# A change to a kernel

A Trainium2 kernel in Tile. Each change is traced through the code before it is run; then its result is given, and at the end why.

## The inputs

From the reference program:

~~~python
D_MODEL = 1024
BATCH = 1
SEQ = 2048
DEPTH = 2
DEC_BATCH = 8
DEC_SEQ = 4
PAST_LEN = 4096
PAGE_SIZE = 128
N_MIXERS = 2
N_ATTN_LAYERS = (DEPTH + N_MIXERS - 1) // N_MIXERS
N_RWKV_LAYERS = DEPTH // N_MIXERS
N_META = 16
RMS_EPS = 1e-6
A_HEADS = 16
A_KV_HEADS = 4
A_GROUP = A_HEADS // A_KV_HEADS
A_HEAD_DIM = 64
A_WIDTH = A_HEADS * A_HEAD_DIM
A_KV_WIDTH = A_KV_HEADS * A_HEAD_DIM
WINDOW = 128
BLOCK = 128
N_BUCKETS = 32
MAX_DISTANCE = 128
R_HEAD_DIM = 64
R_HEADS = D_MODEL // R_HEAD_DIM
R_WIDTH = R_HEADS * R_HEAD_DIM
DECAY_LORA = 64
ICLR_LORA = 64
GN_EPS = 64e-5
N_SHIFT_MIX = 6
kernel_name = "hybrid_swa_sink_rwkv7_step"
_drawn_inputs = setup_inputs
def setup_inputs(seed: int = 0) -> dict:
    key = jax.random.key(seed)
    ks = jax.random.split(key, 32)
    nrm = jax.random.normal
    f32 = jnp.float32
    NA, NR = N_ATTN_LAYERS, N_RWKV_LAYERS
    return {
        "x_prompt": nrm(ks[0], (BATCH, SEQ, D_MODEL), f32),
        "x_sample": nrm(ks[1], (DEC_BATCH, DEC_SEQ, D_MODEL), f32),
        "cache_win_k": nrm(ks[2], (NA, DEC_BATCH, min(WINDOW, PAST_LEN), A_KV_HEADS, A_HEAD_DIM), f32),
        "cache_win_v": nrm(ks[3], (NA, DEC_BATCH, min(WINDOW, PAST_LEN), A_KV_HEADS, A_HEAD_DIM), f32),
        "state_wkv": 0.3 * nrm(ks[4], (NR, DEC_BATCH, R_HEADS, R_HEAD_DIM, R_HEAD_DIM), f32),
        "state_shift": nrm(ks[5], (NR, DEC_BATCH, D_MODEL), f32),
        "meta_tokens": nrm(ks[6], (N_META, D_MODEL), f32),
        "rel_bias_table": 0.5 * nrm(ks[7], (N_BUCKETS, A_HEADS), f32),
        "norm_gain": 1.0 + 0.05 * nrm(ks[8], (DEPTH, D_MODEL), f32),
        "final_gain": 1.0 + 0.05 * nrm(ks[9], (D_MODEL,), f32),
        "attn_w_in": nrm(ks[10], (NA, D_MODEL, 2 * A_WIDTH + 2 * A_KV_WIDTH), f32) * D_MODEL ** -0.5,
        "attn_sinks": 0.5 * nrm(ks[11], (NA, A_HEADS), f32),
        "attn_w_out": nrm(ks[12], (NA, A_WIDTH, D_MODEL), f32) * A_WIDTH ** -0.5,
        "rwkv_mu": jax.random.uniform(ks[13], (NR, N_SHIFT_MIX, D_MODEL), f32),
        "rwkv_w_in": nrm(ks[14], (NR, 4, D_MODEL, R_WIDTH), f32) * D_MODEL ** -0.5,
        "rwkv_w0": -1.0 + 0.5 * nrm(ks[15], (NR, R_WIDTH), f32),
        "rwkv_w1": nrm(ks[16], (NR, D_MODEL, DECAY_LORA), f32) * D_MODEL ** -0.5,
        "rwkv_w2": 0.5 * nrm(ks[17], (NR, DECAY_LORA, R_WIDTH), f32) * DECAY_LORA ** -0.5,
        "rwkv_a0": 0.5 * nrm(ks[18], (NR, R_WIDTH), f32),
        "rwkv_a1": nrm(ks[19], (NR, D_MODEL, ICLR_LORA), f32) * D_MODEL ** -0.5,
        "rwkv_a2": 0.5 * nrm(ks[20], (NR, ICLR_LORA, R_WIDTH), f32) * ICLR_LORA ** -0.5,
        "rwkv_k_k": 0.85 + 0.05 * nrm(ks[21], (NR, R_WIDTH), f32),
        "rwkv_k_a": 1.0 + 0.05 * nrm(ks[22], (NR, R_WIDTH), f32),
        "rwkv_r_k": 0.1 * nrm(ks[23], (NR, R_HEADS, R_HEAD_DIM), f32),
        "rwkv_ln_gamma": 1.0 + 0.05 * nrm(ks[24], (NR, R_WIDTH), f32),
        "rwkv_ln_beta": 0.02 * nrm(ks[25], (NR, R_WIDTH), f32),
        "rwkv_w_out": nrm(ks[26], (NR, R_WIDTH, D_MODEL), f32) * R_WIDTH ** -0.5,
    }
def setup_inputs(seed=0):
    import zlib
    import numpy as np
    out = dict(_drawn_inputs(seed))
    spreads = {}
    factors = {'attn_sinks': 8.0, 'rwkv_k_k': 4.482, 'rwkv_ln_gamma': 2.707, 'rwkv_ln_beta': 6.633}
    for name, (base, spread) in spreads.items():
        noise = np.random.default_rng([zlib.crc32(name.encode()), seed]).standard_normal(out[name].shape)
        drawn = base * np.exp(spread * noise) if base else spread * noise
        out[name] = __import__('jax').numpy.asarray(drawn.astype(out[name].dtype))
    for name, factor in factors.items():
        out[name] = (out[name] * factor).astype(out[name].dtype)
    return out
~~~

## The kernel

This version passes the check below. Parts that the changes do not touch are left out, as marked.

~~~python
import math
from contextlib import ExitStack
import numpy as np
import concourse.bass as bass
import concourse.tile as tile
from concourse import mybir
from concourse._compat import with_exitstack
F32 = mybir.dt.float32
F16 = mybir.dt.float16
I32 = mybir.dt.int32
AF = mybir.ActivationFunctionType
ALU = mybir.AluOpType
# ... lines 13 to 15 left out
P = 128
D = 1024
KC = 8
NB = 8
# ... lines 20 to 24 left out
def tile_hybrid_step(ctx: ExitStack, tc: tile.TileContext, a, o, c):
    nc = tc.nc
    v_, s_, g_, t_ = nc.vector, nc.scalar, nc.gpsimd, nc.tensor
# ... lines 28 to 36 left out
        v_.scalar_tensor_tensor(out=out, in0=in0, scalar=scalar, in1=in1, op0=op0, op1=op1)
# ... lines 38 to 41 left out
    dramr = ctx.enter_context(tc.tile_pool(name="dramr", bufs=3, space=DRAM))
# ... lines 43 to 45 left out
    g_.memset(mhalf, -0.5)
# ... lines 47 to 57 left out
    def scratch(name, shape, dt=F32):
        return [dram.tile(shape(t), dt, name=f"{name}_{t}") for t in range(NT + 1)]
    y0_d = scratch("y0", lambda t: [P, 2, KC, ntok(t)], F16)
    h1_d = scratch("h1", lambda t: [ntok(t), D])
    v_d = scratch("v", lambda t: [ntok(t), 2, 512])
    def per_block(name, shape, dt=F32):
        return [dram.tile(shape(width[b]), dt, name=f"{name}_{b}") for b in range(len(blocks))]
# ... lines 65 to 74 left out
    def rms_scale(pool, x, n, junk):
# ... lines 76 to 78 left out
        g_.tensor_scalar(out=ms[:n], in0=ssq[:n], scalar1=1.0 / D, scalar2=1e-6, op0=ALU.mult, op1=ALU.add)
        rs = pool.tile([P, 1], F32, name="rs", bufs=2)
        tt(g_, rs[:n], ms[:n], mhalf[:n, 0:1], ALU.pow)
# ... lines 82 to 95 left out
    def dense_steps(ps, w, x):
        for kc in range(KC):
# ... lines 98 to 100 left out
            yield 0.64
    def load_block(wpool, stg, tag, pieces, shape, name, gain=None, wtag=None, late=False, **kw):
# ... lines 103 to 106 left out
        if gain is not None:
            stt(st, st, WSC, gain.broadcast_to([P] + shape), ALU.mult, ALU.mult)
            split(w[:, :, 0, :], w[:, :, 1, :], st)
        else:
# ... lines 111 to 113 left out
            else:
                act(st, st, scale=WSC)
                tt(g_, w[:, :, 1, :], st, w[:, :, 0, :], ALU.subtract)
# ... lines 117 to 121 left out
    w2h_d = dram.tile([P, 2, D], F16, name="w2h_d")
    w2l_d = dram.tile([66, 2, D], F16, name="w2l_d")
    def lora_factors(pool, tag):
        for q, (wn, bn) in enumerate((("rwkv_w2", "rwkv_w0"), ("rwkv_a2", "rwkv_a0"))):
            st = pool.tile([P, D], F32, name="w2st", tag=tag)
            dma(st[0:64], a[wn][0])
            dma(st[64:65], a[bn])
            sp = pool.tile([65, 2, D], F16, name="w2sp", tag=tag)
# ... lines 130 to 136 left out
        ch, kp = i // 4, i % 4
# ... lines 138 to 153 left out
    ws = wsx.enter_context(tc.tile_pool(name="ws", bufs=1, reuse_waits="tile"))
    with ExitStack() as ph:
        cs = ph.enter_context(tc.tile_pool(name="c0", bufs=1))
        wk = ph.enter_context(tc.tile_pool(name="wk0", bufs=1))
        pd = ph.enter_context(tc.tile_pool(name="pd0", bufs=2, space=PSUM))
        pa = ph.enter_context(tc.tile_pool(name="pa0", bufs=1, space=PSUM))
        big = ph.enter_context(tc.tile_pool(name="big0", bufs=4))
# ... lines 161 to 163 left out
        def load_x(t):
            n = ntok(t)
            x = big.tile([P, D], F32, name="x", tag="big")
            if t == 0:
                g_.memset(x[0:32], 0.0)
# ... lines 169 to 173 left out
        def prep(b):
            nb = width[b]
            xp = wk.tile([P, 2, KC, nb], F16, name="xp", tag="xp", bufs=1)
            for t in blocks[b]:
                n, off = ntok(t), place[t][1]
                x = load_x(t)
                xn = big.tile([P, D], F32, name="xn", tag="big")
# ... lines 181 to 222 left out
        v_.tensor_scalar(out=sinks, in0=sinks, scalar1=8.0, scalar2=None, op0=ALU.mult)
# ... lines 224 to 275 left out
        def softmax(s, rows, nh, w, sk):
            mx = wk.tile([P, 16], F32, name="mx", bufs=3)
            v_.tensor_reduce(out=mx[:rows, :nh], in_=s, axis=AX.X, op=ALU.max)
# ... lines 279 to 281 left out
            es = wk.tile([P, 16], F32, name="es", bufs=3)
            tt(v_, es[:rows, :nh], sk, mx[:rows, :nh], ALU.subtract)
            act(es[:rows, :nh], es[:rows, :nh], AF.Exp, scale=0.125)
# ... lines 285 to 287 left out
            tt(v_, sm[:rows, :nh], sm[:rows, :nh], es[:rows, :nh], ALU.add)
            v_.reciprocal(out=sm[:rows, :nh], in_=sm[:rows, :nh])
            tt(v_, s, s, sm[:rows, :nh].unsqueeze(2).broadcast_to([rows, nh, w]), ALU.mult)
        def store_y(t, y):
            n = ntok(t)
            yp = wk.tile([P, 2, KC, n], F16, name="yp", tag="yp", bufs=1)
            split(yp[:, 0], yp[:, 1], y)
            dma(y0_d[t], yp)
        def attend(t, kpair, koff, kprev, poff, vt, vprev, qp, gT, off):
            for gi in range(2):
                oT = pa.tile([P, 4, P], F32, name="oT", tag="oT", bufs=1)
                for half in range(2):
# ... lines 300 to 313 left out
                    tt(g_, ss, ss, bias[:, 4 * kv:4 * kv + 4, :], ALU.add)
# ... lines 315 to 349 left out
        def sample_attend(y0):
            sS = smp.tile([P, NB, 160], F32, name="sS")
            nmask = smp.tile([P, NB, 32], F32, name="nmask")
# ... lines 353 to 356 left out
            g_.memset(brow, 0.0)
            ssink = smp.tile([P, 1], F32, name="ssink")
            g_.memset(ssink, 0.0)
# ... lines 360 to 364 left out
            v_.tensor_copy(out=sS[:, :, 0:128], in_=cm[:, None, :].broadcast_to([P, NB, 128]))
            v_.tensor_copy(out=sS[:, :, 128:160], in_=nmask)
            for b in range(NB):
                nv = sS[:, b, 128 + 4 * b:132 + 4 * b]
                tt(v_, nv, nv, brow[:, 0:4], ALU.add)
            qS = smp.tile([P, NB, KC, 4], F32, name="qS")
# ... lines 371 to 381 left out
            for b in range(NB):
                dma(o["new_k_s"][0, b].rearrange("s h d -> s (h d)")[124:128, :], kts[4 * b:4 * b + 4])
                dma(o["new_v_s"][0, b].rearrange("s h d -> s (h d)")[124:128, :], vs0[4 * b:4 * b + 4])
            for b in range(NB):
# ... lines 386 to 400 left out
            softmax(sS, P, NB, 160, ssink[:, 0:1].broadcast_to([P, NB]))
            os_ = pa.tile([P, 8, 32], F32, name="oT", tag="oT", bufs=1)
            for b in range(NB):
# ... lines 404 to 418 left out
        smp = sx.enter_context(tc.tile_pool(name="smp", bufs=1))
# ... lines 420 to 422 left out
        for b in range(nblk):
# ... lines 424 to 426 left out
            else:
                w_o = [load_block(ws, big, "big", out_rows(kp, ch), [2, 512], f"wo{ch}{kp}", None, f"ws{ch * 4 + kp}", late=True) for ch in range(2) for kp in range(4)]
                w_r = [load_block(ws, big, "big", [(whole, rw[0][:, :, i * P:(i + 1) * P])], [KC, P], f"wr{i}", None,
                                  f"ws{8 + i}", late=True) for i in range(8)]
            if b == 0:
# ... lines 432 to 439 left out
                g_.memset(kprev, 0.0)
                v_.tensor_copy(out=kprev[:, :, :, 112:128], in_=kp[:, :, :, 16:32])
                vprev = smp.tile([P, 256], F32, name="vprev0")
                g_.memset(vprev, 0.0)
# ... lines 444 to 466 left out
        v_.tensor_copy(out=kt_o.rearrange("p (i c) -> p i c", i=2), in_=ktm[:, 0:2, :])
# ... lines 468 to 471 left out
    wp = wpx.enter_context(tc.tile_pool(name="w1", bufs=1, reuse_waits="tile"))
# ... lines 473 to 494 left out
    def load_consts():
# ... lines 496 to 499 left out
        w2h = wp.tile([P, 2, D], F16, name="w2h")
        dma(w2h, w2h_d)
        w2l = wp.tile([66, 2, D], F16, name="w2l")
        dma(w2l, w2l_d)
        k_k = vec("k_k", "rwkv_k_k")
        v_.tensor_scalar(out=k_k, in0=k_k, scalar1=-1.0, scalar2=None, op0=ALU.mult)
        k_a = vec("k_a", "rwkv_k_a")
        k_b = wp.tile([P, KC, 1], F32, name="k_b")
        v_.tensor_scalar(out=k_b, in0=k_a, scalar1=-0.5, scalar2=1.0, op0=ALU.mult, op1=ALU.add)
        k_h = wp.tile([P, KC, 1], F32, name="k_h")
        v_.tensor_scalar(out=k_h, in0=k_a, scalar1=0.5, scalar2=None, op0=ALU.mult)
# ... lines 511 to 523 left out
        for i in range(2):
            l2 = wp.tile([66, 2, 256], F16, name=f"l2_{i}")
            g_.memset(l2[64:66], 1.0)
# ... lines 527 to 529 left out
    with ExitStack() as ph:
        cs = ph.enter_context(tc.tile_pool(name="c1", bufs=1, reuse_waits="tile"))
        wk = ph.enter_context(tc.tile_pool(name="wk1", bufs=1, reuse_waits="tile"))
        big = ph.enter_context(tc.tile_pool(name="big1", bufs=4, reuse_waits="tile"))
        pd = ph.enter_context(tc.tile_pool(name="pd1", bufs=5, space=PSUM, reuse_waits="tile"))
        pm = ph.enter_context(tc.tile_pool(name="pm1", bufs=2, space=PSUM, reuse_waits="tile"))
        pl = ph.enter_context(tc.tile_pool(name="pl1", bufs=1, space=PSUM, reuse_waits="tile"))
        st_ = {"xlast": None}
        def stage1(b):
# ... lines 539 to 542 left out
            else:
                g_.memset(xn[:, :, 0:1], 0.0)
            for t in blocks[b]:
                n, off = ntok(t), place[t][1]
                yp = wk.tile([P, 2, KC, n], F16, name="yp", tag="yp", bufs=2)
                dma(yp, y0_d[t])
                h = big.tile([P, D], F32, name="h", tag="big")
                if t == 0:
                    g_.memset(h[0:32], 0.0)
# ... lines 552 to 555 left out
                for ch in range(2):
                    ps = pd.tile([P, 512], F32, name="pd", tag="pd")
                    dense_xs(ps[:n], lambda kc, part: w_o[ch * 4 + kc // 2][:, kc % 2, part, :],
                             lambda kc, part: yp[:, part, kc, :])
# ... lines 560 to 562 left out
                xs = big.tile([P, D], F32, name="xs", tag="big")
# ... lines 564 to 578 left out
        def shift_out(src, rows, dst):
            sh = big.tile([8, D], F32, name="sh", tag="big")
# ... lines 581 to 586 left out
        def delta(b, xn):
# ... lines 588 to 590 left out
            if b > 0:
                tt(g_, dx, xn[:, :, 0:nb], xc, ALU.subtract)
            else:
                st = big.tile([8, D], F32, name="sst", tag="big")
# ... lines 595 to 598 left out
                g_.memset(dx[:, :, 0:1], 0.0)
# ... lines 600 to 647 left out
        for b in range(nblk):
# ... lines 649 to 655 left out
            for _ in range(-(-8 // nblk)):
                if loads:
                    loads.pop(0)()
    with ExitStack() as ph:
        wk = ph.enter_context(tc.tile_pool(name="wk2", bufs=1, reuse_waits="tile"))
        wv = ph.enter_context(tc.tile_pool(name="wv", bufs=1, reuse_waits="tile"))
        pd = ph.enter_context(tc.tile_pool(name="pd2", bufs=6, space=PSUM, reuse_waits="tile"))
        pm = ph.enter_context(tc.tile_pool(name="pm2", bufs=2, space=PSUM, reuse_waits="tile"))
        c32 = lambda x: x.rearrange("p g (c j) -> p g c j", j=32)
        XM = 2
        def inputs(b):
# ... lines 667 to 674 left out
            if b > 0:
                tt(g_, dx, xn[:, :, 0:nb], xn[:, :, 1:nb + 1], ALU.subtract)
# ... lines 677 to 679 left out
        def runs(b):
            res = []
            for i, (t, off, n, kind) in enumerate(units):
                if t in blocks[b]:
                    res.append((i, place[t][1] + off, n, kind))
            return res
        def spans(b):
# ... lines 687 to 689 left out
            return [([i], off, n, kind) for i, off, n, kind in rs]
        def scaled(b, i0, ps, span, pes, sq, rkh):
            us, off, n, kind = span
            nch, c0 = n // 32, off // 32
# ... lines 694 to 698 left out
            W = 33 if kind != "s" else 32
            lw = wk.tile([P, 2, nch, W], F32, name="lw", tag="lw", bufs=1)
            aa = wk.tile([P, 2, n], F32, name="aa", tag="aa", bufs=1)
            if kind != "s":
                g_.memset(lw[:, :, :, 0], 0.0)
# ... lines 704 to 706 left out
            g_.tensor_scalar(out=Pt, in0=Pt, scalar1=DECAY, scalar2=DECAY, op0=ALU.mult, op1=ALU.add)
            lwf = lw.rearrange("p g c j -> p (g c j)")
            v_.tensor_tensor_scan(out=lwf, data0=rst0 if kind == "s" else rst[:, :2 * nch * 33], data1=lwf, initial=0.0,
# ... lines 710 to 713 left out
            if kind == "s":
# ... lines 715 to 719 left out
                v_.tensor_copy(out=pes[us[0]][:, gs], in_=lw[:, :, 0, 3:32:4])
            else:
                Pp = lw[:, :, :, 0:32]
                for x, i in enumerate(us):
# ... lines 724 to 726 left out
            tt(g_, kk, k, k_k[:, gs].broadcast_to([P, 2, n]), ALU.mult)
            act(sq[:, :, cols], kk, AF.Square)
            bk = ws.tile([P, 2, nch, 64], F32, name="bko", tag=f"ws{4 + (i0 // 2) % 2}")
            ar = ws.tile([P, nch, 2, 64], F32, name="aro", tag=f"ws{6 + (i0 // 2) % 2}")
# ... lines 731 to 735 left out
            tt(g_, k, aa, k, ALU.mult)
# ... lines 737 to 740 left out
            dma(bk_d[b][:, gs, c0:c0 + nch, :], bk)
            dma(ar_d[b][:, c0:c0 + nch, gs, :], ar)
            tt(g_, rkh[:, :, cols], r, k, ALU.mult)
# ... lines 744 to 747 left out
        def norms(b, hp):
# ... lines 749 to 756 left out
            for i, off, n, kind in runs(b):
# ... lines 758 to 766 left out
        for x, b in enumerate(order):
# ... lines 768 to 771 left out
            pes = {i: wk.tile([P, KC, 8 if kind == "s" else n // 32], F32, name="peo", tag=f"pe{x % 2}", bufs=2)
                   for x, (i, off, n, kind) in enumerate(runs(b))}
# ... lines 774 to 802 left out
            if follow is not None:
# ... lines 804 to 811 left out
                             lambda kc, part: prv[kc // 4][:, (kc // 2) % 2, part, kc % 2, off:off + n])
                    act(res[:n, :, 4 * ch:4 * ch + 4, :], ps[:n].rearrange("p (g e d) -> p e g d", e=2, d=64), scale=1.0 / WSC)
                dma(v_d[t].rearrange("n e x -> n (e x)"), res[:n].rearrange("p e g d -> p (e g d)"))
                for x in sums:
                    head_sums(hp, *x)
                sums = []
            norms(b, hp)
# ... lines 819 to 827 stand in the diff
        pf = ph.enter_context(tc.tile_pool(name="pf", bufs=2, space=PSUM, reuse_waits="tile"))
        pr = ph.enter_context(tc.tile_pool(name="pr", bufs=1, space=PSUM, reuse_waits="tile"))
        SQ = 1
        nbuf = {"L": 6, "BK": 4, "Z": 3}
        smk = cs.tile([P, 64], F32, name="smk")
        dma(smk, c["wmask"])
        smk_s = cs.tile([P, 64], F32, name="smk_s")
        dma(smk_s, c["wmask_s"])
        smk_a = cs.tile([P, 32], F32, name="smk_a")
        v_.tensor_copy(out=smk_a, in_=smk_s[:, 0:32])
        for i in range(2):
            g_.memset(smk[64 * i:64 * i + 32, 0:32], 0.0)
            g_.memset(smk_s[64 * i:64 * i + 32, 0:32], 0.0)
        bmk = cs.tile([P, NB], F32, name="bmk")
# ... lines 842 to 844 left out
        LSs = []
        for i in range(4):
            st = ls.tile([P, 2, KC, 64], F32, name=f"LS_{i}", tag=f"LS_{i}")
            for e, es_ in HS:
                g_.tensor_copy(out=st[es_, e], in_=ident[es_, None, es_].broadcast_to([64, KC, 64]))
            LSs.append(st)
        Zs = [ls.tile([P, 2, KC, 64], F32, name=f"Z_{i}", tag=f"Z_{i}") for i in range(nbuf["Z"])]
# ... lines 852 to 859 stand in the diff
            for i in range(8):
                w = ls.tile([P, 2, 2, 512], F16, name=f"{key}{i}", tag=f"{key}{i}")
                dma(w, wsp_d[m][i])
                dst.append(w)
        def late_consts():
            for dst, key in ((lng, "rwkv_ln_gamma"), (lnb, "rwkv_ln_beta")):
                gv = a[key].rearrange("o (g e d) -> o e g d", e=2, d=64)
                for e in range(2):
                    dma(dst[:, e], gv[:, e].broadcast_to([P, 8, 64]))
            dma(fg, a["final_gain"].rearrange("(o d) -> o d", o=1).broadcast_to([P, D]))
        class Unit:
            pass
        def begin(idx, t, off, n, kind):
            u = Unit()
            u.idx, u.t, u.off, u.n, u.kind = idx, t, off, n, kind
            u.nch = n // 32
            u.np = (u.nch + 1) // 2
            u.cols = slice(off, off + n)
            u.Z, u.LS = [], [None, None]
            u.blk, u.c0 = place[t][0], (place[t][1] + off) // 32
            return u
        def scores(u, c2):
            nch = u.nch
            mk = smk_s if u.kind == "s" else smk
            w = min(2, nch - 2 * c2)
            L = u.L[c2]
            c0 = u.c0 + 2 * c2
            for e, ps_ in HS:
                with tc.high_priority(offset=5000):
                    g_.memset(L[OS[e], e], 0.0)
                dma(L[ps_, e].rearrange("p c g x -> p (c g x)"), ar_d[u.blk][ps_, c0:c0 + w].rearrange("p c g x -> p (c g x)"))
            for half in range(2):
                hs = slice(half * 4, half * 4 + 4)
                BK = u.BK[half]
                ps = pz.tile([P, 4, 2, 64], F32, name="pz", tag="pz")
                for j in range(4):
                    for cc in range(w):
                        mm(ps[64 * cc:64 * cc + 64, j], BK[:, j, 2 * c2 + cc, :], L[:, :, cc, half * 4 + j, :], True, True)
                for cc in range(w):
                    r0 = 64 * cc
                    for e in range(2):
                        la = u.LAs[32 * (1 - e):32 * (1 - e) + 32, half, 2 * c2 + cc]
                        if u.kind == "s":
# ... lines 903 to 905 left out
                    for e in range(2):
                        tt(v_, L[OS[e], e, cc, hs, :], ps[r0:r0 + 64, :, e, :],
                           mk[r0:r0 + 64, None, :].broadcast_to([64, 4, 64]), ALU.mult)
        def inverse(u):
            nch = u.nch
            nl = nch * 16
            la_d = dramr.tile([2, nl // 2, 32, 32], F32, name="la_d", tag=f"la_d{nch}")
            tt_d = dramr.tile([32, 4, 4 * nch * 32], F32, name="tt_d", tag=f"tt_d{nch}")
# ... lines 914 to 923 stand in the diff
            X, XT = XX[:, 0], XX[:, 1]
            ln = wk.tile([P, 32], F32, name="ln", tag="ln", bufs=2)
            if nch < 4:
                g_.memset(LA, 0.0)
                g_.memset(ln, 1.0)
            for hh in range(2):
                dma(LA[hh * 64:hh * 64 + nl], la_d.rearrange("e l j i -> (e l) j i"))
                dma(ln[hh * 64:hh * 64 + nl], ln_d[u.idx].rearrange("q c g i -> (q c g) i"))
            tt(eng, LA, LA, ln.unsqueeze(2).broadcast_to([P, 32, 32]), ALU.mult)
            dma(X, c["laneid"])
            for j in range(16 if u.kind == "m" else 0, 31):
                cc, w = j // 2 + 1, 31 - j
                tt(eng, XT[:, :cc, :w], LA[:, j:j + 1, j + 1:].broadcast_to([P, cc, w]),
# ... lines 937 to 943 stand in the diff
            dma(TT[:, :nch].rearrange("p c g i -> p (c g i)"), tt_d.rearrange("k q x -> q k x"))
        def quad(e, gh):
            return 32 * (gh + 2 * (1 - e))
        def elementwise(u):
            u.pe = wk.tile([P, KC, 8 if u.kind == "s" else u.nch], F32, name="pe", tag="pe", bufs=4)
            dma(u.pe, pe_d[u.idx])
            if u.kind != "m":
                u.bont = wk.tile([P, 16], F32, name="bont", tag="bont", bufs=4)
                dma(u.bont[:u.n], bo_d[u.idx])
            u.BK = []
            for half in range(2):
                hs = slice(half * 4, half * 4 + 4)
                if u.kind == "p":
# ... lines 957 to 964 stand in the diff
            u.LAs = wk.tile([64, 2, u.nch, 4, 32], F32, name="LAs", tag="LAs", bufs=1)
# ... lines 966 to 976 stand in the diff
            inverse(u)
            yield 0.8
        Zcount = [0]
        def new_Z(u, ch):
            Z = Zs[Zcount[0] % nbuf["Z"]]
            Zcount[0] += 1
            for e in range(2):
                load_v(u, ch, e, Z)
            return Z
        def load_v(u, ch, e, Z):
            b0, r0 = OS[e].start, u.off + ch * 32
            dma(Z[b0 + 32:b0 + 64, e].rearrange("p g d -> p (g d)"), v_d[u.t][r0:r0 + 32, e, :])
        LScount = [0]
# ... lines 990 to 996 stand in the diff
            for half in range(2):
                hs = slice(half * 4, half * 4 + 4)
                ps = pk.tile([P, 4, 2, 64], F32, name="kt", tag="kt", bufs=1)
                for j in range(4):
                    t_.transpose(out=ps[:w * 64, j].rearrange("p e d -> p (e d)"),
                                 in_=u.BK[half][:, j, 2 * c2:2 * c2 + w, :].rearrange("p c x -> p (c x)"), identity=ident)
                for cc in range(w):
                    for e in range(2):
                        act(u.LS[c2][cc][OS[e], e, hs, :], ps[cc * 64:cc * 64 + 64, :, e, :])
        def solve(u, ch, Z, RU, R0s):
            for i in range(4):
                for gh in range(2):
                    for e in range(2):
                        q = slice(quad(e, gh), quad(e, gh) + 32)
                        m = mm(RU[q, 1, i, :], u.TT[q, ch, i, :], R0s[q, i, :], True, True)
            for gh in range(2):
                for e in range(2):
                    b0, q0 = OS[e].start, quad(e, gh)
                    last = act(Z[b0:b0 + 32, e, gh * 4:gh * 4 + 4, :], RU[q0:q0 + 32, 1])
            return m, last
        anchors = {}
        def released():
            st = ExitStack()
            for x in anchors.values():
                st.enter_context(tc.issue_after(x))
            return st
        def run(gen, budget=None):
            with released():
                while budget is None or budget > 0:
                    x = next(gen, None)
                    if x is None:
                        return
                    if budget is not None:
                        budget -= x
        def chain(u, ch):
            Z, L, LS = u.Z[ch], u.L[ch // 2][:, :, ch % 2], u.LS[ch // 2][ch % 2]
            RU = pr.tile([P, 2, 4, 64], F32, name="RU", tag="RU", bufs=1)
            for i in range(4):
                for gh in range(2):
                    for e in range(2):
                        gr, q0 = gh * 4 + i, quad(e, gh)
                        anchors["PE"] = mm(RU[q0:q0 + 32, 0, i, :], L[:, e, gr, 0:32], Z[:, e, gr, :], True, True)
            if ch + 1 < u.nch:
                Zn = new_Z(u, ch + 1)
                u.Z.append(Zn)
            elif u.next is not None:
                Zn = new_Z(u.next, 0)
                u.next.Z.append(Zn)
            else:
                Zn = None
            R0s = wk.tile([P, 4, 64], F32, name="R0s", tag="R0s", bufs=1)
            anchors["ACT"] = act(R0s, RU[:, 0])
            yield
            anchors["PE"], anchors["ACT"] = solve(u, ch, Z, RU, R0s)
            yield
            Sp = pr.tile([P, KC, 64], F32, name="Sp", tag="Sp", bufs=1)
            for gr in range(KC):
                for e, ps_ in HS:
                    anchors["PE"] = mm(Sp[ps_, gr, :], LS[:, e, gr, :], Z[:, e, gr, :], True, True)
            if Zn is None:
# ... lines 1057 to 1061 left out
        def outputs(u, ch):
            if ch == 0:
                u.Y = [pr.tile([P, KC, 64], F32, name=f"Y{e}", tag=f"Y{e}", bufs=1) for e in range(2)]
            for gr in range(KC):
                for e in range(2):
                    mm(u.Y[e][32 * ch:32 * ch + 32, gr, :], u.L[ch // 2][:, e, ch % 2, gr, 32:64],
                       u.Z[ch][:, e, gr, :], True, True)
        def sample_chain(u):
# ... lines 1070 to 1078 stand in the diff
                sl = sls[0]
# ... lines 1080 to 1086 stand in the diff
                act(ST.rearrange("p b v -> p (b v)"), ps.rearrange("p a b -> p (a b)"))
                return ST
            for gr in range(KC):
                ST = old_state(gr)
                Am = Ams[gr % 2]
                v_.memset(Am, 0.0)
                for e, ps_ in HS:
                    for b in range(NB):
                        av = Am[ps_, b].rearrange("p (x t) -> p x t", x=2)[:, :, 4 * b:4 * b + 4]
                        v_.tensor_copy(out=av, in_=L[ps_, e, gr].rearrange("p (x t) -> p x t", x=2)[:, :, 4 * b:4 * b + 4])
                ps = pz.tile([P, 512], F32, name="pz", tag="pz")
                for b in range(NB):
                    for e, ps_ in HS:
                        mm(ps[ps_, 0:64], Am[ps_, b, :], ST[ps_, b, :], b == 0, b == NB - 1)
                for e, ps_ in HS:
                    q0 = quad(e, gr // 4)
                    act(R0s[q0:q0 + 32, gr % 4, :], ps[e * 64:e * 64 + 32, 0:64])
                    act(ysum[:, e, gr, :], ps[e * 64 + 32:e * 64 + 64, 0:64])
                if gr % 2 == 1:
                    yield 0.8
            RU = pr.tile([P, 2, 4, 64], F32, name="RU", tag="RU", bufs=1)
            for gr in range(KC):
                for e in range(2):
                    q0 = quad(e, gr // 4)
                    mm(RU[q0:q0 + 32, 0, gr % 4, :], L[OS[e], e, gr, 0:32], Z[OS[e], e, gr, :], True, True)
            tt(v_, R0s, R0s, RU[:, 0], ALU.add)
            solve(u, 0, Z, RU, R0s)
            u.Y = []
            for e in range(2):
                ps = pz.tile([P, KC, 64], F32, name="pz", tag="pz")
                for gr in range(KC):
                    mm(ps[0:32, gr, :], L[OS[e], e, gr, 32:64], Z[OS[e], e, gr, :], True, True)
                tt(v_, ysum[:, e], ysum[:, e], ps[0:32], ALU.add)
                u.Y.append(ysum[:, e])
            u.Ys = ysum
            yield 0.8
            u.done = True
            for gr in range(KC):
                ST = old_state(gr)
                um = ums[gr % 2]
                for e in range(2):
                    tt(v_, um[OS[e]], Z[OS[e], e, gr, None, :].broadcast_to([64, NB, 64]),
                       bmk[OS[e]].unsqueeze(2).broadcast_to([64, NB, 64]), ALU.mult)
                Sp = pz.tile([P, NB, 64], F32, name="pz", tag="pz")
                for e, ps_ in HS:
                    mm(Sp[ps_].rearrange("p b v -> p (b v)"), LS[OS[e], e, gr, :],
                       um[OS[e]].rearrange("p b v -> p (b v)"), True, True)
                tt(v_, ST, ST, Sp, ALU.add)
                tt(v_, ST, ST, u.pe[:, gr, :].unsqueeze(2).broadcast_to([P, NB, 64]), ALU.mult)
                ps = pz.tile([P, 4, P], F32, name="pz", tag="pz")
# ... lines 1137 to 1140 left out
                for b2 in range(2):
                    for e in range(2):
                        dma(so[b2, :, gr, :, e], sl[b2 * 64:b2 * 64 + 64, :, e])
                if gr % 2 == 1:
                    yield 0.8
        def group_norm(u):
            n = u.n
# ... lines 1148 to 1154 stand in the diff
            bc = lambda x: x[:n].unsqueeze(2).broadcast_to([n, 16, 64])
            for e in range(2):
                v_.tensor_reduce(out=mean[:n, e * 8:e * 8 + 8], in_=u.Y[e][:n], axis=AX.X, op=ALU.add)
                yield 0.6
            v_.tensor_scalar(out=mean[:n], in0=mean[:n], scalar1=1.0 / 64, scalar2=None, op0=ALU.mult)
            for e in range(2):
                tt(v_, u.ytm[:n, e], u.Y[e][:n], mean[:n, e * 8:e * 8 + 8].unsqueeze(2).broadcast_to([n, 8, 64]), ALU.subtract)
                yield 0.6
            for e in range(2):
                ysq = wk.tile([P, 8, 64], F32, name="ysq", tag="ysq", bufs=SQ)
                act(ysq[:n], u.ytm[:n, e], AF.Square)
                v_.tensor_reduce(out=var[:n, e * 8:e * 8 + 8], in_=ysq[:n], axis=AX.X, op=ALU.add)
                yield 0.6
            with tc.high_priority(offset=5000):
                g_.tensor_scalar(out=var[:n], in0=var[:n], scalar1=1.0 / 64, scalar2=64e-5, op0=ALU.mult, op1=ALU.add)
                tt(g_, var[:n], var[:n], mhalf[:n], ALU.pow)
            tt(v_, y, y, bc(var), ALU.mult)
            yield 1.1
            yf = u.ytm[:n]
            tt(v_, yf, yf, lng[:n], ALU.mult)
            yield 1.1
            tt(v_, yf, yf, lnb[:n], ALU.add)
            yield 1.1
            for e in range(2):
                vt = wk.tile([P, 8, 64], F32, name="vt", tag="ysq", bufs=SQ)
                dma(vt[:n].rearrange("p g d -> p (g d)"), v_d[u.t][u.cols, e, :])
                tt(v_, vt[:n], vt[:n], u.bont[:n, 8 - e * 8:16 - e * 8].unsqueeze(2).broadcast_to([n, 8, 64]), ALU.mult)
                tt(v_, u.ytm[:n, e], u.ytm[:n, e], vt[:n], ALU.add)
                yield 1.2
        def gate(u, ch):
            n = u.n
            if ch == 0:
                u.yp = []
                bi, off = place[u.t]
                u.xg = wk.tile([P, KC // 2, 2, 2, n], F16, name="xg", tag="xg", bufs=1)
                dma(u.xg.rearrange("p q h u n -> p (q h u) n"),
                    xg_d[bi].rearrange("p q h u n -> p (q h u) n")[:, :, off + u.off:off + u.off + n])
            hs = slice(4 * ch, 4 * ch + 4)
            ps = pf.tile([P, 512], F32, name="pd", tag="pf")
            yield from dense_steps(ps[:n], lambda kc, part: w_g[ch * 4 + kc // 2][:, kc % 2, part, :],
                                   lambda kc, part: u.xg[:, kc // 2, part, kc % 2, :])
            gt = wk.tile([P, 512], F32, name="gt", tag="ysq", bufs=SQ)
            act(gt[:n], ps[:n], AF.Tanh, scale=0.5 / WSC)
            stt(gt[:n], gt[:n], 1.0, ps[:n], ALU.add, ALU.mult)
            g4 = gt[:n].rearrange("p (g e d) -> p g e d", e=2, d=64)
            tt(v_, g4, g4, u.ytm[:n, :, hs, :].rearrange("p e g d -> p g e d"), ALU.mult)
            yps = pf.tile([P, 4, n], F32, name="yps", tag="pf")
            for j in range(4):
                t_.transpose(out=yps[:, j, :], in_=gt[:n, j * P:(j + 1) * P], identity=ident[:n, :n])
            yp = wk.tile([P, 2, 4, n], F16, name="yp", tag="yp", bufs=2)
            act(yp[:, 0], yps, scale=1.0 / WSC)
            stt(yp[:, 1], yps, 1.0 / WSC, yp[:, 0], ALU.mult, ALU.subtract)
            u.yp.append(yp)
            yield 0.5
# ... lines 1209 to 1215 stand in the diff
            sl = slice(ch * 512, (ch + 1) * 512)
            ps = pf.tile([P, 512], F32, name="po", tag="pf")
            yield from dense_steps(ps[:n], lambda kc, part: w_o[ch * 4 + kc // 2][:, kc % 2, part, :],
                                   lambda kc, part: u.yp[kc // 4][:, part, kc % 4, :])
            stt(h1[:n, sl], ps[:n], 0.5 / WSC, h1[:n, sl], ALU.mult, ALU.add)
            sq = wk.tile([P, 512], F32, name="sq", tag="ysq", bufs=SQ)
            act(sq[:n], h1[:n, sl], AF.Square, accum_out=u.ssq[:n, ch:ch + 1])
            if ch == 1:
                ms = wk.tile([P, 2], F32, name="ms2", bufs=2)
                with tc.high_priority(offset=5000):
                    g_.tensor_scalar(out=ms[:n], in0=u.ssq[:n], scalar1=1.0 / D, scalar2=0.5e-6, op0=ALU.mult, op1=ALU.add)
                    tt(g_, ms[:n, 0:1], ms[:n, 0:1], ms[:n, 1:2], ALU.add)
                    tt(g_, ms[:n, 0:1], ms[:n, 0:1], mhalf[:n, 0:1], ALU.pow)
                stt(h1[:n], h1[:n], ms[:n, 0:1], fg[:n], ALU.mult, ALU.mult)
                if t == 0:
                    dma(o["y_sample"].rearrange("b t d -> (b t) d"), h1[:32])
                else:
                    dma(o["y_prompt"][0, (t - 1) * P:t * P, :], h1)
        us = [begin(i, *x) for i, x in enumerate(units[:-1])]
        for i, u in enumerate(us):
            u.next = us[i + 1] if i + 1 < len(us) else None
# ... lines 1237 to 1243 stand in the diff
            sample.Z.append(Z)
# ... lines 1245 to 1250 stand in the diff
        Z0 = new_Z(us[0], 0)
        for e, ps_ in HS:
            g_.memset(Z0[ps_, e], 0.0)
        us[0].Z.append(Z0)
# ... lines 1255 to 1274 stand in the diff
                norm = group_norm(us[i - 1])
                ew[0] = ew[1] = norm
                pe[2], pe[3] = gate(us[i - 1], 0), gate(us[i - 1], 1)
            ahead = elementwise(us[i + 2]) if i + 2 < len(us) else idle()
            for ch in range(u.nch):
                rec = chain(u, ch)
                next(rec)
                run(ew[ch], 1.2)
                run(pe[ch], 1.2)
                next(rec)
                run(ew[ch], 1.8)
                run(pe[ch], 1.9)
                next(rec, None)
                if ch == 1:
# ... lines 1289 to 1295 stand in the diff
                    if ch == 0 and u.np == 2:
                        keys(u, 1)
# ... lines 1298 to 1321 stand in the diff
        "rwkv_r_k", "rwkv_ln_gamma", "rwkv_ln_beta", "rwkv_w_out"]
def _consts():
    f = np.float32
    q = np.arange(P)[:, None]
    j = np.arange(P)[None, :]
    out = {"ident": np.eye(P, dtype=f), "flip": np.ascontiguousarray(np.eye(P, dtype=f)[::-1])}
    rel = (127 - np.arange(256)) % 128
# ... lines 1329 to 1340 left out
    b = np.arange(NB)
# ... lines 1342 to 1347 left out
    same = (jj[:, None] // 4 == t32[None, :] // 4).astype(f)
# ... lines 1349 to 1366 left out
def _outs(seq):
    return [("y_prompt", (1, seq, D)), ("y_sample", (8, 4, D)), ("new_k_p", (1, 1, 128, 4, 64)),
            ("new_v_p", (1, 1, 128, 4, 64)), ("new_wkv_p", (1, 1, 16, 64, 64)), ("new_shift_p", (1, 1, D)),
            ("new_k_s", (1, 8, 128, 4, 64)), ("new_v_s", (1, 8, 128, 4, 64)), ("new_wkv_s", (1, 8, 16, 64, 64)),
            ("new_shift_s", (1, 8, D))]
def build(inputs):
# ... lines 1373 to 1375 left out
    for name in _INS:
        x = np.ascontiguousarray(inputs[name])
        arrays["in_" + name] = x
        a[name] = nc.dram_tensor("in_" + name, x.shape, mybir.dt.from_np(x.dtype), kind="ExternalInput").ap()
    for name, x in _consts().items():
        x = np.ascontiguousarray(x)
        arrays["c_" + name] = x
        c[name] = nc.dram_tensor("c_" + name, x.shape, mybir.dt.from_np(x.dtype), kind="ExternalInput").ap()
    outs = _outs(inputs["x_prompt"].shape[1])
    for name, shape in outs:
        o[name] = nc.dram_tensor("out_" + name, shape, F32, kind="ExternalOutput").ap()
    with tile.TileContext(nc, schedule_with_timeline_sim=True) as tc:
        tile_hybrid_step(tc, a, o, c)
    return nc, arrays, ["out_" + name for name, _ in outs]
def kernel(**inputs):
    from concourse.bass_utils import run_bass_kernel_spmd
# ... lines 1392 to 1394 left out
~~~

## The check

Each version is built for the chip and then run in the instruction-level simulator with its race detector on. The run must end, and the outputs must be finite and agree with the reference within bounds. A version can fail by a data race, a semaphore race, a deadlock, NaN or inf, wrong values, a read of memory that it has not written, or a refusal by the build. The simulator fills memory that was never written with NaN and refuses most reads of bytes that still belong to an earlier tile. Tile gives a tile its slot at its first write; tiles of one tag take their slots in the order in which the code first writes them, while other ready work may be reordered; a deadlock over slots is found when the kernel is built. The race detector takes semaphore waits and drains, with what follows from them, as order. Queue order serves between TensorE's matmuls and transposes, except in the row-tile case below; on another engine it does not order a compute instruction's write after an earlier compute instruction's read, whatever the distance. It also counts as data races, when nothing orders them, two engines on one PSUM bank and 32-partition quadrant, reads included; two matmuls from different row tiles of one tiling mode into one bank and quadrant; and two Pool instructions in which different Q7 cores both read or both write the same 16 partitions, the cores being counted from each operand's start partition. A wait on an engine's compute instruction covers its earlier compute instructions. Most reads of SBUF or PSUM bytes last written under another tensor's name are refused, padding included.

## Change 1, to the kernel above

~~~diff
--- before.py
+++ after.py
@@ -819,9 +819,11 @@
     wpx.close()
     wsx.close()
     with ExitStack() as ph:
+        lt = ph.enter_context(tc.tile_pool(name="lt", bufs=1, reuse_waits="tile"))
+        es = ph.enter_context(tc.tile_pool(name="es", bufs=1, reuse_waits="tile"))
+        wl = ph.enter_context(tc.tile_pool(name="wl", bufs=1, reuse_waits="tile"))
+        wk = ph.enter_context(tc.tile_pool(name="wk3", bufs=1, reuse_waits="tile"))
         cs = ph.enter_context(tc.tile_pool(name="c3", bufs=1, reuse_waits="tile"))
-        es = ph.enter_context(tc.tile_pool(name="es", bufs=1, reuse_waits="tile"))
-        wk = ph.enter_context(tc.tile_pool(name="wk3", bufs=1, reuse_waits="tile"))
         ls = ph.enter_context(tc.tile_pool(name="ls", bufs=1, reuse_waits="tile"))
         pz = ph.enter_context(tc.tile_pool(name="pz", bufs=1, space=PSUM, reuse_waits="tile"))
         pk = ph.enter_context(tc.tile_pool(name="pk", bufs=1, space=PSUM, reuse_waits="tile"))
@@ -852,8 +854,8 @@
         for e in range(2):
             for i in range(nbuf["Z"]):
                 g_.memset(Zs[i][OS[e].start:OS[e].start + 32, e], 0.0)
-        lng = ls.tile([P, 2, 8, 64], F32, name="lng")
-        lnb = ls.tile([P, 2, 8, 64], F32, name="lnb")
+        lng = lt.tile([P, 2, 8, 64], F32, name="lng")
+        lnb = lt.tile([P, 2, 8, 64], F32, name="lnb")
         fg = ls.tile([P, D], F32, name="fg")
         w_g, w_o = [], []
         def load_w(m, dst, key):
@@ -914,10 +916,11 @@
             for e in range(2):
                 dma(la_d[e].rearrange("l j i -> j l i"),
                     u.LAs[32 * e:32 * e + 32].rearrange("p h c g i -> p (h c g) i"))
-            eng = g_ if u.kind == "p" else v_
+            eng = v_ if u.kind == "m" else g_
             if u.kind == "m":
-                LA = ls.tile([P, 32, 32], F32, name="LAm", tag="wg2")
-                XX = ls.tile([P, 2, 16, 32], F32, name="Xm", tag="wg3")
+                room = wl.tile([P, 2, 32 * 32], F32, name="roomm", tag="L", bufs=nbuf["L"])
+                LA = room[:, 0].rearrange("p (j i) -> p j i", i=32)
+                XX = room[:, 1].rearrange("p (a k i) -> p a k i", a=2, i=32)
             else:
                 LA = wk.tile([P, 32, 32], F32, name="LA", tag="LA")
                 XX = wk.tile([P, 2, 16, 32], F32, name="X", tag="X")
@@ -937,7 +940,7 @@
                    X[:, :cc, j:j + 1].broadcast_to([P, cc, w]), ALU.mult)
                 tt(eng, X[:, :cc, j + 1:], X[:, :cc, j + 1:], XT[:, :cc, :w], ALU.add)
             tt(eng, X, X, ln[:, None, :].broadcast_to([P, 16, 32]), ALU.mult)
-            u.TT = TT = (ls.tile([P, nch, 4, 32], F32, name="TTm", tag="wg4") if u.kind == "m" else
+            u.TT = TT = (wk.tile([P, nch, 4, 32], F32, name="TTs", tag="TTs") if u.kind != "p" else
                          wk.tile([P, nch, 4, 32], F32, name="TT", tag="TT", bufs=2))
             for hh in range(2):
                 dma(tt_d[hh:32:2].rearrange("k q (l i) -> (q l) k i", i=32), X[hh * 64:hh * 64 + nl])
@@ -957,8 +960,8 @@
                     BK = es.tile([P, 4, 4, 64], F32, name="BK", tag="BK", bufs=nbuf["BK"])
                 else:
                     if half == 0:
-                        u.BKs = (ls.tile([P, 2, 4, 1, 64], F32, name="BKm", tag="wg1") if u.kind == "m" else
-                                 ls.tile([P, 2, 4, 1, 64], F32, name="BKs", tag="wo1"))
+                        room = wl.tile([P, 2, 2 * KC * 64], F32, name="rooml", tag="L", bufs=nbuf["L"])
+                        u.BKs = room[:, 1, 0:512].rearrange("p (h g c x) -> p h g c x", h=2, g=4, c=1)
                     BK = u.BKs[:, half]
                 dma(BK, bk_d[u.blk][:, hs, u.c0:u.c0 + u.nch, :])
                 u.BK.append(BK)
@@ -966,11 +969,9 @@
             u.L = []
             for c2 in range(u.np):
                 if u.kind == "p":
-                    L = wk.tile([P, 2, 2, KC, 64], F32, name="L", tag="L", bufs=nbuf["L"])
-                elif u.kind == "m":
-                    L = ls.tile([P, 2, 1, KC, 64], F32, name="Lm", tag="wg0")
+                    L = wl.tile([P, 2, 2, KC, 64], F32, name="L", tag="L", bufs=nbuf["L"])
                 else:
-                    L = ls.tile([P, 2, 1, KC, 64], F32, name="Ls", tag="wo0")
+                    L = room[:, 0].rearrange("p (e c g x) -> p e c g x", e=2, c=1, g=KC)
                 u.L.append(L)
                 scores(u, c2)
                 yield 0.8
@@ -990,7 +991,7 @@
         def keys(u, c2):
             w = min(2, u.nch - 2 * c2)
             if u.kind == "s":
-                u.LS[c2] = [ls.tile([P, 2, KC, 64], F32, name="LSs", tag="wo7")]
+                u.LS[c2] = [u.room[:, 1]]
             else:
                 u.LS[c2] = [LSs[(LScount[0] + cc) % 4] for cc in range(w)]
                 LScount[0] += 2
@@ -1070,9 +1071,11 @@
             sw = a["state_wkv"][0].rearrange("(bp b2) (g e) v k -> b2 v g bp e k", b2=2, e=2)
             so = o["new_wkv_s"][0].rearrange("(bp b2) (g e) v k -> b2 v g bp e k", b2=2, e=2)
             Z, L, LS = u.Z[0], u.L[0][:, :, 0], u.LS[0][0]
-            ysum = wk.tile([32, 2, KC, 64], F32, name="ysum", tag="h1", bufs=1)
-            R0s = wk.tile([P, 4, 64], F32, name="R0s", tag="yp", bufs=2)
-            room = [ls.tile([P, 2, NB * 64], F32, name=f"room{i}", tag=f"wo{2 + i}") for i in range(4)]
+            ysum = wk.tile([32, 2, KC, 64], F32, name="ysum", tag="LA")
+            R0s = wk.tile([P, 4, 64], F32, name="R0s", tag="X")
+            room = [es.tile([P, 2, NB * 64], F32, name=f"room{i}", tag="BK", bufs=nbuf["BK"]) for i in range(2)]
+            r2 = wl.tile([P, 2, 2, NB * 64], F32, name="room2", tag="L", bufs=nbuf["L"])
+            room += [r2[:, 0], r2[:, 1]]
             STs, Ams, ums = [[room[x][:, i].rearrange("p (b v) -> p b v", b=NB) for i in range(2)] for x in range(3)]
             sls = [room[3][:, i].rearrange("p (a b c) -> p a b c", a=4, b=2) for i in range(2)]
             def old_state(gr):
@@ -1080,7 +1083,7 @@
                 for b2 in range(2):
                     for e in range(2):
                         dma(sl[b2 * 64:b2 * 64 + 64, :, e], sw[b2, :, gr, :, e])
-                ps = pz.tile([P, 4, P], F32, name="pz", tag="pz")
+                ps = pk.tile([P, 4, P], F32, name="kt", tag="kt", bufs=1)
                 for bp in range(4):
                     t_.transpose(out=ps[:, bp, :], in_=sl[:, bp].rearrange("p e k -> p (e k)"), identity=ident)
                 ST = STs[gr % 2]
@@ -1148,7 +1151,7 @@
             if u.kind == "s":
                 u.ytm = u.Ys
             else:
-                u.ytm = wk.tile([P, 2, 8, 64], F32, name="ytm", tag="ytm", bufs=1)
+                u.ytm = lt.tile([P, 2, 8, 64], F32, name="ytm", tag="ytm", bufs=1)
             y = u.ytm[:n].rearrange("p e g d -> p (e g) d")
             mean = wk.tile([P, 16], F32, name="mean", tag="mean", bufs=2)
             var = wk.tile([P, 16], F32, name="var", tag="var", bufs=2)
@@ -1209,7 +1212,7 @@
         def project_out(u, ch):
             n, t = u.n, u.t
             if ch == 0:
-                u.h1 = wk.tile([P, D], F32, name="h1", tag="h1", bufs=1)
+                u.h1 = lt.tile([P, D], F32, name="h1", tag="h1", bufs=1)
                 u.ssq = wk.tile([P, 2], F32, name="ssq2", bufs=2)
                 dma(u.h1[:n], h1_d[t] if t else h1_d[0][32:64])
             h1 = u.h1
@@ -1237,7 +1240,8 @@
         sample = begin(len(us), *units[-1])
         def sample_all():
             yield from elementwise(sample)
-            Z = ls.tile([P, 2, KC, 64], F32, name="Zs", tag="wo6")
+            sample.room = wl.tile([P, 2, 2, KC, 64], F32, name="rooms", tag="L", bufs=nbuf["L"])
+            Z = sample.room[:, 0]
             for e in range(2):
                 g_.memset(Z[OS[e].start:OS[e].start + 32, e], 0.0)
                 load_v(sample, 0, e, Z)
@@ -1245,6 +1249,11 @@
             keys(sample, 0)
             yield 0.8
             yield from sample_chain(sample)
+            yield from group_norm(sample)
+            for ch in range(2):
+                yield from gate(sample, ch)
+            for ch in range(2):
+                yield from project_out(sample, ch)
         for u in us[1::-1]:
             for _ in elementwise(u):
                 pass
@@ -1255,20 +1264,11 @@
         keys(us[0], 0)
         late_consts()
         load_w(0, w_g, "wg")
+        load_w(1, w_o, "wo")
         background = sample_all()
-        next(background)
-        next(background)
-        def both(*gens):
-            for x in gens:
-                yield from x
         idle = lambda: iter(())
         for i, u in enumerate(us):
             pe, ew = [idle()] * 4, [idle()] * 4
-            if i < 2:
-                pe = [background] * 4
-            if i == 2:
-                pe[0] = both(group_norm(sample), gate(sample, 0), gate(sample, 1))
-                pe[1] = both(project_out(sample, 0), project_out(sample, 1))
             if i > 2:
                 pe[0], pe[1] = project_out(us[i - 2], 0), project_out(us[i - 2], 1)
             if i > 1:
@@ -1289,7 +1289,7 @@
                     run(ew[ch])
                 elif ch == 0:
                     run(ew[ch], 2.0)
-                run(pe[ch], 6.0 if i < 2 else None)
+                run(pe[ch])
                 with released():
                     if u.kind == "p":
                         outputs(u, ch)
@@ -1298,24 +1298,30 @@
                     if u.next is not None and ch == min(2, u.nch - 1):
                         keys(u.next, 0)
                     next(ahead, None)
+                if i + 2 >= len(us):
+                    run(background, 1.6)
             with released():
                 for _ in ahead:
                     pass
-            if i == 1:
-                run(background)
-                load_w(1, w_o, "wo")
         S = us[-1].S
-        so = wk.tile([64, KC, 2, 64], F32, name="so", tag="L", bufs=nbuf["L"])
+        so = wl.tile([64, KC, 2, 64], F32, name="so", tag="L", bufs=nbuf["L"])
         for hf in range(2):
             ps = pz.tile([P, 4, P], F32, name="pz", tag="pz")
             for j in range(4):
                 t_.transpose(out=ps[:64, j, :], in_=S[:, hf * 4 + j, :], identity=ident)
             act(so[:, hf * 4:hf * 4 + 4].rearrange("p g e k -> p g (e k)"), ps[:64])
         dma(o["new_wkv_p"][0, 0].rearrange("h v k -> v h k"), so.rearrange("v g e k -> v (g e) k"))
-        for g in (group_norm(us[-1]), project_out(us[-2], 0), project_out(us[-2], 1), gate(us[-1], 0), gate(us[-1], 1),
-                  project_out(us[-1], 0), project_out(us[-1], 1)):
-            for _ in g:
-                pass
+        def rest():
+            yield from group_norm(us[-1])
+            for x in (us[-2], us[-1]):
+                if x is us[-1]:
+                    for ch in range(2):
+                        yield from gate(x, ch)
+                    yield from background
+                for ch in range(2):
+                    yield from project_out(x, ch)
+        for _ in rest():
+            pass
 _INS = ["x_prompt", "x_sample", "cache_win_k", "cache_win_v", "state_wkv", "state_shift", "meta_tokens",
         "rel_bias_table", "norm_gain", "final_gain", "attn_w_in", "attn_sinks", "attn_w_out", "rwkv_mu",
         "rwkv_w_in", "rwkv_w0", "rwkv_w1", "rwkv_w2", "rwkv_a0", "rwkv_a1", "rwkv_a2", "rwkv_k_k", "rwkv_k_a",
~~~

### Trace

1. Hunks in order.
- Pools: `lt` and `wl` are new, `es` and `wk` are reordered before `cs`.
- `lng`, `lnb` move to `lt`.
- `inverse`: the engine becomes `g_` for the sample; the meta unit's `LA`, `XX` become views of `roomm`, tag `L`.
- `TTs` (tag `TTs`, one slot) serves the meta and sample units.
- `BKs` and the small `L` become views of `rooml`, tag `L`; p-unit `L` moves to `wl`.
- `keys`: the sample's `LS` is `u.room[:, 1]`.
- `sample_chain`: `ysum` takes tag `LA`, `R0s` tag `X`, two rooms tag `BK`, `room2` tag `L`.
- `old_state` takes PSUM tag `kt` instead of `pz`.
- `ytm`, `h1` move to `lt`.
- `sample_all`: `rooms`, tag `L`; group norm, gates and projections are appended.
- Scheduling: `w_o` is loaded at once, the background moves to the last two units, the tail becomes `rest()`.

2. Shapes of the views. A p-unit `L` is 2·2·8·64·4 = 8192 bytes. `roomm` is 2·1024·4 = 8192, split into 32×32 and 2×16×32 floats. `rooml` is 2·1024·4 = 8192; `room[:, 0]` holds 2·1·8·64 = 1024 floats, and `room[:, 1, 0:512]` holds 2·4·1·64 = 512. `room2` and `rooms` are 8192. Each room under `BK` is 2·512·4 = 4096, equal to a `BK` of 4·4·64·4. All views fit their tags. `ysum` is 4096 bytes in an `LA` slot of 4096; `R0s` is 1024 in an `X` slot of 4096. The space growth visible is `TTs`, 512 bytes, so no sum is formed.

3. Is any new name used before it is bound? In `elementwise`, `room` is bound at `half == 0` for non-p units and read only in their `else` branch. `sample.room` is set before `keys(sample, 0)`. `elementwise(sample)` does not call `keys`. Nothing is unbound.

4. `L` slots, six. The loop `us[1::-1]` builds `us[1]` first (two slots), then `us[0]` (`rooml`, `roomm`), making four. At i = 0 `us[2]` takes two more. At i = 1 `us[3]` takes the slots left by `us[0]`, whose readers were emitted by the end of i = 0. A middle trip holds units i, i+1, i+2 at two each, with unit i+2 taking what unit i−1 left. At i = len−2 nothing is ahead, so the sample's `rooml` and `rooms` take two free slots. `room2` waits for a slot of `us[-2]`, whose readers are its own chain and outputs. Do those depend on the sample? `keys(us[-2], 1)` is emitted at ch 0, and the background trails each trip. The chain reads nothing of the sample, so the slot frees. `so` is the sixth live tile at the end and takes the other `us[-2]` slot.

5. `BK` slots, four. `keys(u, 1)` at ch 0 ends the use of `us[-2]`'s pair, and `run(background, 1.6)` comes at the end of that trip. `room0` and `room1` therefore get two freed slots.

6. How far does the background get in the loop? It is called when `i + 2 >= len(us)`, that is for two units of four chunks: eight calls of 1.6. The generator yields 0.8 twice in `elementwise`, once in `sample_all`, four times in the first loop of `sample_chain`, once in its middle, and four times in its last loop: twelve yields, six calls. `group_norm(sample)` then yields 0.6 six times, which calls seven and eight consume at three each. It stops before `tt(v_, y, y, bc(var), ALU.mult)`. So the sample's gates and projections are untouched when the loop ends. Some slack in the count changes nothing, since 9.3 units of group norm lie before the first gate and only 3.2 are left.

7. `mean` and `var`, two slots: `us[-2]`, then the sample, then `us[-1]` in `rest()`. The third takes `us[-2]`'s slot, already finished with. In the norms, gates and projections, `ysq` with `SQ = 1` is written and consumed between yields. These are consistent.

8. The tail, by hand. `rest()` runs `group_norm(us[-1])`. With x = `us[-2]` it emits both `project_out(us[-2], ·)`, which end the use of `us[-2]`'s two `yp` tiles. With x = `us[-1]` it emits `gate(us[-1], 0)` and `gate(us[-1], 1)`. Each executes `yp = wk.tile([P, 2, 4, n], F16, name="yp", tag="yp", bufs=2)` and `u.yp.append(yp)`. Both slots now belong to `us[-1]`.

9. Next comes `yield from background`, before the projections of `us[-1]`. It emits the remaining group norm, then `gate(sample, 0)`, whose `act(yp[:, 0], yps, scale=1.0 / WSC)` is the first write of a third `yp`. With two slots it must wait until a tile of `us[-1]` is released. Who still reads those? `project_out` reads `u.yp[kc // 4]` for all kc in both halves, and for `us[-1]` these calls are emitted only after the background is exhausted. So the sample's `yp` waits on instructions later in the code.

10. Can the later projections be moved ahead, since other ready work may be reordered? They need `ps = pf.tile([P, 512], F32, name="po", tag="pf")`. Tag `pf` has two slots and is first written in code order: the sample's gate `pd` and `yps`, its second gate's pair, its two `po`, then `us[-1]`'s `po`. The sample's first `po` is first written by matmuls reading `u.yp` of the sample, which is the tile waiting in step 9. So `us[-1]`'s `po` cannot be first written before the sample's `po`, the sample's `po` needs the sample's `yp`, and that needs the release by `us[-1]`'s matmuls. The cycle is closed.

11. `h1` waits behind it. `u.h1 = lt.tile([P, D], F32, name="h1", tag="h1", bufs=1)` gives the sample the only slot first, and `us[-1]`'s `h1` waits for the sample's projections to finish. Both paths lead back to the same tile. In the old tail, `project_out(us[-1], ·)` followed `gate(us[-1], ·)` directly, and the sample's gates and projections stood together at i = 2.

12. Remaining places. `kt` is now shared by `old_state` and `keys`. At i = len−2 `old_state` may wait for `room2`, hence for `us[-2]`'s `L`, while `keys(us[-1], 0)` follows at ch 2; `us[-2]`'s chain does not need those keys, so no second cycle appears. `g_` operands in `inverse` (`LA`, `XX`, `ln`) are all SBUF, which suits GpSimd: the Trainium skill's PSUM page bars that engine from PSUM only. `TTs` is reused by the sample long after `us[0]`'s solve.

13. Weighing: the cycle over `yp` (two slots) and `pf` does not hang on timing. It holds on every schedule because `pf` tiles are first written in code order. No other fault came out of the printed lines. The forecast is a slot deadlock, found when the kernel is built.

Verdict before the run: it deadlocks (chance of passing: 4 in 100).

### Result

The version deadlocked.

~~~text
DeadlockException: Deadlock detected!
Tile h1_31806 (needed by I-31808, InstDMACopy from kernel.py::39) is waiting for a slot of tag 'h1' (without tag= or offset=, a tile's tag is its name) of pool 'lt' (bufs=1); all of that tag's slots are held by h1_31741.
Tile yp_31701 (needed by I-31702, InstActivation from kernel.py::33) is waiting for a slot of tag 'yp' (without tag= or offset=, a tile's tag is its name) of pool 'wk3' (bufs=2); all of that tag's slots are held by yp_31612, yp_31649.
If the tiles on a line above must be live at the same time, raise bufs= for their tag or give some of them another tag.
  line 1398, in kernel: nc, arrays, outs = build(inputs)
  line 1393, in build: with tile.TileContext(nc, schedule_with_timeline_sim=True) as tc:
~~~

## Why change 1 failed

Another version passed the same check. Against the failing version:

~~~diff
--- before.py
+++ after.py
@@ -1249,11 +1249,6 @@
             keys(sample, 0)
             yield 0.8
             yield from sample_chain(sample)
-            yield from group_norm(sample)
-            for ch in range(2):
-                yield from gate(sample, ch)
-            for ch in range(2):
-                yield from project_out(sample, ch)
         for u in us[1::-1]:
             for _ in elementwise(u):
                 pass
@@ -1313,11 +1308,14 @@
         dma(o["new_wkv_p"][0, 0].rearrange("h v k -> v h k"), so.rearrange("v g e k -> v (g e) k"))
         def rest():
             yield from group_norm(us[-1])
-            for x in (us[-2], us[-1]):
-                if x is us[-1]:
-                    for ch in range(2):
-                        yield from gate(x, ch)
-                    yield from background
+            for ch in range(2):
+                yield from project_out(us[-2], ch)
+            yield from background
+            for x in (sample, us[-1]):
+                if x is sample:
+                    yield from group_norm(x)
+                for ch in range(2):
+                    yield from gate(x, ch)
                 for ch in range(2):
                     yield from project_out(x, ch)
         for _ in rest():
~~~

In `rest()`, `gate(us[-1], 0)` and `gate(us[-1], 1)` each write a `yp` tile. The tag has `bufs=2`, so both slots (`yp_31612`, `yp_31649`) belong to `us[-1]` until its two `project_out` calls have read `u.yp[kc // 4]`.

`yield from background` comes next and still holds the sample's gates. The first one's `act(yp[:, 0], yps, scale=1.0 / WSC)` needs a third slot: this is `yp_31701`, an InstActivation.

The slots are freed only by `us[-1]`'s projection matmuls. Their `po` tiles come after the sample's `po` tiles in tag `pf`, and the sample's matmuls read the waiting `yp`. Likewise `h1` has one slot. The sample takes it first (likely `h1_31741`, traced between its gates and its projections), and `us[-1]`'s DMA waits as `h1_31806`. The `yp` slots and the order in `pf` close the cycle.

The rule comes from the check's statement, that tiles of one tag are first written in code order, and from the message.

The repair cures it. The first hunk removes norm, gates and projections from `sample_all`. The second runs gates then projections for `sample`, and only then for `us[-1]`, so at most two `yp` are live. The earlier kernel was protected because no other gate stood between `us[-1]`'s gates and projections, and the sample's work was finished at `i == 2`.

On a chip. The build stops while the instructions are being ordered, so no program exists and nothing reaches a chip.

The trace in hindsight. The forecast was right, for the reported cause. Steps 8 to 10 decided it: two `yp` slots held by `us[-1]`, a third asked for by the sample's first gate, and `pf` order blocking the release. Step 11 also predicted the `h1` line of the message.

Recounted: twelve background yields of 0.8 use six of the eight calls, six yields of 0.6 use the last two, and 9.3 units of norm precede the first gate.

Four chunks per unit for the last two units rests on the left-out list `units`. The passing version keeps the `L`, `BK`, `LA`, `X` and `kt` sharing, so the doubts of steps 2, 4, 5 and 12 are settled for the simulator.

To carry over. When a generator's work is moved between another unit's producer and consumer, count the live tiles of each tag both use, here `yp` with two slots and `h1` with one. Then check whether the consumer that frees them is itself ordered behind the newcomer in a third tag such as `pf`.
